# A change to a kernel

A Trainium2 kernel in raw Bass. Each change is traced through the code before it is run; then its result is given, and at the end why.

## The inputs

From the reference program:

~~~python
D_MODEL = 1024
BATCH = 1
SEQ = 256
DEPTH = 2
HEAD_DIM = 64
ROT_DIM = HEAD_DIM // 4
ROPE_THETA = 500000.0
NORM_EPS = 1e-6
Q_BLOCK = 128
D_FF = 2816
NEG_INF = -1e30
A_GROUPS = 4
A_CHUNK = 128
A_WIDTH = A_GROUPS * HEAD_DIM
B_HEADS = 12
B_KV_HEADS = 3
B_WIDTH = B_HEADS * HEAD_DIM
B_KV_WIDTH = B_KV_HEADS * HEAD_DIM
CMP_LEN = 32
CMP_STRIDE = 16
CMP_HIDDEN = 256
SLC_BLOCK = 64
SLC_TOPN = 8
WINDOW = 512
N_BRANCH = 3
FORCE_SCORE = 1e4
C_HEADS = 8
C_WIDTH = C_HEADS * HEAD_DIM
IDX_HEADS = 4
IDX_DIM = 32
IDX_ROT = IDX_DIM // 4
DSA_TOPK = 256
D_HEADS = 8
D_WIDTH = D_HEADS * HEAD_DIM
MOBA_BLOCK = 256
MOBA_TOPK = 3
EVEN_SPLITS = (2 * A_WIDTH, B_WIDTH) + (B_KV_WIDTH,) * 6 + (B_HEADS * N_BRANCH,)
ODD_SPLITS = (C_WIDTH, HEAD_DIM, HEAD_DIM, IDX_HEADS * IDX_DIM, IDX_DIM, IDX_HEADS, D_WIDTH, D_WIDTH, D_WIDTH)
EVEN_IN = sum(EVEN_SPLITS)
ODD_IN = sum(ODD_SPLITS)
MIX_OUT = A_WIDTH + B_WIDTH
N_EVEN = (DEPTH + 1) // 2
N_ODD = DEPTH // 2
DEPTH_2 = 1
def setup_inputs(seed=0):
    out = dict(first_inputs(seed))
    for name, value in second_inputs(seed + 1).items():
        if name != "x":
            out[name + "_2"] = value
    return out
def setup_inputs(seed=0):
    import zlib
    import numpy as np
    out = dict(_drawn_inputs(seed))
    spreads = {}
    factors = {'ev_cmp_pos_k': 4.312,
     'g_mix_2': 3.409,
     'w1_2': 3.445,
     'w2_2': 3.109,
     'a0_2': 3.999,
     'k_k_2': 62.1,
     'k_a_2': 2.902,
     'lnx_g_2': 58.16,
     'lnx_b_2': 40.218,
     'b_rgate_2': 34.49,
     'b_igate_2': 18.587,
     'g_ffn_2': 2.749,
     'b_rg_2': 6.04,
     'b_re_2': 27.786,
     'g_final_2': 28.014,
     'conv_b_2': 7.695,
     'b_ada_f_2': 3.105}
    for name, (base, spread) in spreads.items():
        noise = np.random.default_rng([zlib.crc32(name.encode()), seed]).standard_normal(out[name].shape)
        drawn = base * np.exp(spread * noise) if base else spread * noise
        out[name] = jnp.asarray(drawn.astype(out[name].dtype))
    for name, factor in factors.items():
        out[name] = (out[name] * factor).astype(out[name].dtype)
    return out
~~~

## The kernel

This version passes the check below. Parts that the changes do not touch are left out, as marked.

~~~python
from contextlib import ExitStack
import numpy as np
import concourse.bass as bass
from concourse import mybir
ALU = mybir.AluOpType
ACT = mybir.ActivationFunctionType
F32 = mybir.dt.float32
F32R = mybir.dt.float32r
I32 = mybir.dt.int32
U32 = mybir.dt.uint32
AX = mybir.AxisListType
P = 128
T = 256
# ... lines 14 to 102 left out
    def wait_ge(self, sem, value):
        if self.seen.get(id(sem), 0) < value:
            self.seen[id(sem)] = value
            self.eng.wait_ge(sem, value)
    def up(self, sem):
        self.count[id(sem)] = self.count.get(id(sem), 0) + 1
        self.last = (sem, self.count[id(sem)])
        return sem, 1
    def own(self):
        if self.last is not None:
            self.wait_ge(*self.last)
# ... lines 114 to 119 left out
def split_tables(order):
    slots = [i for i, k in enumerate(order) if k[0] in SPLIT_TAGS]
    place, before, user, cyc = [], [], {}, 0
# ... lines 123 to 132 left out
def build(nc, W, S, K, XI, POS, OUT):
    with ExitStack() as ctx:
# ... lines 135 to 183 left out
        ps = ctx.enter_context(nc.psum_tensor("ps", [P, 8, 512], F32))
        d_pos, d_x, d_cons, d_cols, d_mats, d_out = signals("d_pos d_x d_cons d_cols d_mats d_out")
        d_ring = signals("d_ring0 d_ring1 d_ring2 d_ring3")
        (v_own,) = signals("v_own")
# ... lines 188 to 192 left out
        p_pt, v_z, a_z, p_hT, a_hT, v_hT = signals("p_pt v_z a_z p_hT a_hT v_hT")
        a_mk, p_s, v_nm, a_e, p_t, a_pt, v_pt, p_o, v_o, v_fin = signals("a_mk p_s v_nm a_e p_t a_pt v_pt p_o v_o v_fin")
        p_ot, a_oh, v_ol, p_pr = signals("p_ot a_oh v_ol p_pr")
        g_kv, g_ms, p_kt, a_kt, v_kt, a_uv = signals("g_kv g_ms p_kt a_kt v_kt a_uv")
        a_hid, p_hid, p_kc, p_vb = signals("a_hid p_hid p_kc p_vb")
        p_sg, v_sg, a_gate, p_cs, v_cm, a_ce, v_cp = signals("p_sg v_sg a_gate p_cs v_cm a_ce v_cp")
        p_ct, a_ct, p_co, v_co = signals("p_ct a_ct p_co v_co")
# ... lines 200 to 207 left out
        (v_ev,) = signals("v_ev")
# ... lines 209 to 212 left out
        def C(n, a=None, b=None):
            o, w = COFF[n]
            a, b = (0, w) if a is None else (a, b)
            return cols[:, o + a:o + b]
        def KC(n, a=None, b=None):
            o, w = KOFF[n]
            a, b = (0, w) if a is None else (a, b)
            return cons[:, o + a:o + b]
        ident = KC("ident")
# ... lines 222 to 404 left out
        def act_late_norm(act, q, tag, x, gain, before=(), between=(), columns=False):
# ... lines 406 to 431 left out
        def dve_late_norm(v, q, tag, before=(), between=(), columns=False):
# ... lines 433 to 460 left out
        def pe_units(pe, q, tag, gu_bank, out_bank):
            n, h0, nb = 11, half0(tag), 3
# ... lines 463 to 506 left out
        def act_units(act, q, tag, extra=None):
            n, h0, d0 = 11, half0(tag), down0(tag)
# ... lines 509 to 520 left out
        def dve_units(v, q, tag, extra=None):
            n, h0, d0 = 11, half0(tag), down0(tag)
# ... lines 523 to 581 left out
        def dve_tables(v, q):
# ... lines 583 to 595 left out
            v.tensor_scalar(kk_, kk_, MAGIC, None, ALU.subtract).then_inc(*q.up(v_own))
# ... lines 597 to 611 left out
        def dve_softplus(v, q):
# ... lines 613 to 620 left out
            v.reciprocal(sp[:, 3], sp[:, 3]).then_inc(*q.up(v_own))
# ... lines 622 to 638 left out
        def act_softplus(act, q):
            q.wait_ge(v_tab, 2)
            act.activation(sp[:, 2], sp[:, 1], ACT.Exp, scale=-1.0).then_inc(*q.up(a_tab))
# ... lines 642 to 663 left out
        def act_proj_tok(act, q, tag, ncol, Z):
            n0 = at[(tag, 0, 0)]
            for g in range(5):
# ... lines 667 to 670 left out
                act.activation(Z[:, 1, 512 * g:512 * g + w], ps[:, (2 * g + 1) % 8, 0:w], ACT.Copy, scale=RC[:, 1:2]).then_inc(*q.up(a_z))
# ... lines 672 to 682 left out
        def copied(q, g):
            q.wait_ge(*((v_hT, (g + 1) // 2) if g % 2 else (a_hT, g // 2 + 1)))
        def pairs(Z, c0, n):
            return [Z[:, th, c0 + 128 * p:c0 + 128 * p + 128] for th in range(2) for p in range(n)]
        def twice(Z, c0, n, w=64):
            return [Z[:, th, c0 + w * h:c0 + w * h + w] for h in range(n) for th in range(2)]
        def pe_heads(pe, q, blocks, g0, banks, rows=128):
            for i in range(0, len(blocks), 4):
                g, b = g0 + i // 4, banks[(i // 4) % 2]
                if i >= 8:
                    copied(q, g - 2)
                for w, z in enumerate(blocks[i:i + 4]):
                    hd_ = z.shape[-1]
                    for r in range(0, rows, hd_):
                        o = ps[r:r + hd_, b, w * 128:(w + 1) * 128]
                        m = pe.matmul(o, z, ident, start=True, stop=True) if r else pe.transpose(o, z, ident)
                m.then_inc(*q.up(p_hT))
        def copy_heads(eng, q, dst, n, g0, banks, parity, rows=128):
            for i in range(0, n, 4):
                g, b = g0 + i // 4, banks[(i // 4) % 2]
                if g % 2 != parity:
                    continue
                q.wait_ge(p_hT, g + 1)
                o = dst[:, i:min(i + 4, n), :]
                s = ps[0:rows, b, 0:128 * min(4, n - i)].rearrange("d (h t) -> d h t", t=128)
                if parity:
                    eng.tensor_copy(o, s).then_inc(*q.up(v_hT))
                else:
                    eng.activation(o, s, ACT.Copy).then_inc(*q.up(a_hT))
        def dve_rope(v, q, Z, c0, nh, hd, half, tmp, done):
            zv = Z[:, :, c0:c0 + nh * hd].rearrange("p a (h d) -> p a h d", d=hd)
            x1, x2 = zv[:, :, :, 0:half], zv[:, :, :, half:2 * half]
            step = 8 // half
            sh = [P, 2, nh, half]
            co = cosT.rearrange("p (a f s) -> p a f s", a=2, s=step)[:, :, :, 0].unsqueeze(2).broadcast_to(sh)
            sn = sinT.rearrange("p (a f s) -> p a f s", a=2, s=step)[:, :, :, 0].unsqueeze(2).broadcast_to(sh)
            n = 2 * nh * half
            t1 = tmp[:, 0:n].rearrange("p (a h f) -> p a h f", a=2, h=nh)
            t2 = tmp[:, n:2 * n].rearrange("p (a h f) -> p a h f", a=2, h=nh)
            q.wait_ge(a_tab, 3)
            q.own()
            v.tensor_tensor(t1, x1, sn, ALU.mult).then_inc(*q.up(v_own))
            v.tensor_tensor(t2, x2, sn, ALU.mult).then_inc(*q.up(v_own))
            q.own()
            v.tensor_tensor(x1, x1, co, ALU.mult).then_inc(*q.up(v_own))
            v.tensor_tensor(x2, x2, co, ALU.mult).then_inc(*q.up(v_own))
            q.own()
            v.tensor_tensor(x1, x1, t2, ALU.subtract).then_inc(*q.up(v_own))
            v.tensor_tensor(x2, x2, t1, ALU.add).then_inc(*q.up(done))
        SB = SQ[:, :, :].rearrange("p (a b) t -> p a (b t)", a=2)
        stats = small[:, 200:344].rearrange("p (i n) -> p i n", n=12)
        mkI, mkC, mkS = MK[:, 0:128], MK[:, 128:256], MK[:, 256:640]
        def act_masks(act, q):
            act.activation(mkI, ident, ACT.Copy).then_inc(*q.up(a_mk))
            act.activation(mkC, KC("madd0"), ACT.Copy).then_inc(*q.up(a_mk))
        def item_blocks(th):
            return [(r, kb) for r in range(4) for kb in range(th + 1)]
        def chunks_to(items, i):
            return sum(1 + it[1] for it in items[:i + 1])
        def seconds_to(items, i):
            return sum(it[1] for it in items[:i + 1])
        def score_bank(i, b, nk):
            return ps[:, 2 * (i % 2) + b, 0:2 * nk].rearrange("p (n k) -> p n k", n=2)
        def pe_scores(pe, q, items, i, i0, first):
            br, th, heads, qT, kT, V, mask = items[i]
            nk = 128 * (th + 1)
            if i == 0:
                first(q)
            if i >= 2:
                q.wait_ge(a_e, i0 + i - 1)
# ... lines 753 to 757 left out
            for b in range(2):
                m = pe.matmul(score_bank(i, b, nk)[:, :, c0:nk], mkI, mk.unsqueeze(1).broadcast_to([P, 2, nk - c0]), start=False, stop=True, skip_group_check=True)
            m.then_inc(*q.up(p_s))
        def dve_scores(v, q, items, i, i0):
            nk = 128 * (items[i][1] + 1)
            sview = ps[:, 2 * (i % 2):2 * (i % 2) + 2, 0:2 * nk].rearrange("p b (n k) -> p b n k", n=2)
            q.wait_ge(p_s, i0 + i + 1)
            q.own()
            v.tensor_reduce(stats[:, i, 0:4].rearrange("p (n b) -> p b n", b=2), sview, AX.X, ALU.max).then_inc(*q.up(v_own))
            q.own()
            v.tensor_scalar(stats[:, i, 0:4], stats[:, i, 0:4], -0.125, None, ALU.mult).then_inc(*q.up(v_nm))
        def act_exp(act, q, items, i, i0, ch0):
            nk = 128 * (items[i][1] + 1)
            sbv = SB[:, i % 2, 0:4 * nk].rearrange("p (h k) -> p h k", h=4)
            q.wait_ge(v_nm, i0 + i + 1)
            if i >= 2:
                q.wait_ge(p_t, ch0 + chunks_to(items, i - 2))
            for r in range(4):
                m = act.activation(sbv[:, r, :], score_bank(i, r % 2, nk)[:, r // 2, :], ACT.Exp, bias=stats[:, i, r:r + 1], scale=0.125, accum_out=stats[:, i, 4 + r:5 + r])
            m.then_inc(*q.up(a_e))
        def pe_turn(pe, q, items, i, i0, s0):
            th = items[i][1]
            nk = 128 * (th + 1)
            sbv = SB[:, i % 2, 0:4 * nk].rearrange("p (h k) -> p h k", h=4)
            blk = item_blocks(th)
            q.wait_ge(a_e, i0 + i + 1)
            for c in range(0, len(blk), 4):
                if c == 0 and i:
# ... lines 786 to 791 stand in the diff
        def act_turn(act, q, items, i, i0, ch0, PT):
            q.wait_ge(p_t, ch0 + chunks_to(items, i - 1) + 1)
            if i >= 2:
                q.wait_ge(p_o, i0 + i - 1)
            act.activation(PT[:, i % 2, 0:512], ps[:, 4, :], ACT.Copy).then_inc(*q.up(a_pt))
        def dve_turn(v, q, items, i, i0, ch0, PT):
            if items[i][1] == 0:
                return
            q.wait_ge(p_t, ch0 + chunks_to(items, i))
# ... lines 801 to 815 stand in the diff
                    m = pe.matmul(ps[:, ob, r * 64:(r + 1) * 64], PT[:, i % 2, w * 128:(w + 1) * 128], V(h, kb), start=kb == 0, stop=kb == th)
            m.then_inc(*q.up(p_o))
        def dve_outs(v, q, items, i, i0, finish):
            q.wait_ge(a_e, i0 + i + 1)
# ... lines 820 to 827 stand in the diff
                    pe_scores(pe, q, items, i + 1, i0, first)
                if 0 <= i < n:
# ... lines 830 to 842 stand in the diff
                if i + 1 < n:
                    dve_scores(v, q, items, i + 1, i0)
                if 0 <= i < n:
                    dve_turn(v, q, items, i, i0, ch0, PT)
                next(side, None)
                if i >= 1:
                    dve_outs(v, q, items, i - 1, i0, finish)
                next(side, None)
        def pe_proj_out(pe, q, s, O, done):
            q.wait_ge(*done)
            for n in range(4):
                for w in range(4):
                    th, k = divmod(4 * n + w, 8)
                    m = pe.transpose(ps[:, n, w * 128:(w + 1) * 128], O[:, th, k * 128:(k + 1) * 128], ident)
                m.then_inc(*q.up(p_ot))
# ... lines 858 to 860 left out
        def act_proj_out(act, q, s):
            for n in range(4):
                oh, ol, x = o_parts(n)
                q.wait_ge(p_ot, 4 * s + n + 1)
                act.activation(oh, x, ACT.Copy).then_inc(*q.up(a_oh))
        def dve_proj_out(v, q, s):
            for n in range(4):
                oh, ol, x = o_parts(n)
                q.wait_ge(a_oh, 4 * s + n + 1)
                v.tensor_tensor(ol, x, oh.bitcast(F32), ALU.subtract).then_inc(*q.up(v_ol))
# ... lines 871 to 895 left out
        eZ = get(2 * 2468).rearrange("p (a n) -> p a n", a=2)
        get = carve((0, 2048), (RB, NAR - 640), (2048, 4096))
        eO = get(2 * 1024).rearrange("p (a n) -> p a n", a=2)
        QN = get(1536).rearrange("p (n t) -> p n t", n=12)
        kv2 = get(2 * 2 * 192 * 2).rearrange("p (a w h c d) -> p a w h c d", a=2, w=2, h=3, c=2)
        kct = get(2 * 3 * T).rearrange("p (w h t) -> p w h t", w=2, h=3)
        blk = get(2 * 16 * 45).rearrange("p (w l h n) -> p w l h n", w=2, l=16, h=3)
        uv = get(2 * 512).rearrange("p (a n) -> p a n", a=2)
        eTmp = get(2 * 576)
        hd = get(2 * 3 * 128).rearrange("p (c g r n) -> p c g r n", c=2, g=3, r=4)
        VB = get(3 * 256).rearrange("p (g r d) -> p g r d", g=3, r=4)
        pc = get(2 * 12 * 32).rearrange("p (a h n) -> p a h n", a=2, h=12)
        hid = get(2 * 2 * 45).rearrange("p (w c n) -> p w c n", w=2, c=2)
        hidt = get(2 * 256).rearrange("p (w n) -> p w n", w=2)
        KCB = get(96)[:, 0:90].rearrange("p (g b n) -> p g b n", g=3, b=2)
        eQT = get(1536).rearrange("p (n t) -> p n t", n=12)
        eKT = get(1536).rearrange("p (n t) -> p n t", n=12)
# ... lines 913 to 918 stand in the diff
        sw = C("sgu_wT").rearrange("p (g t) -> p g t", g=4)
        gv = gts.rearrange("p a (h r) -> p a h r", r=3)
        Ob = eO[:, :, 256:1024].rearrange("p a (h d) -> p a h d", h=12)
        cst = small[:, 128:200].rearrange("p (k a h) -> p k a h", k=3, a=2)
        def causal_of(mixer):
            def causal(q, th):
                q.wait_ge(a_mk, 2 * mixer + 2)
                return mkC, 128 * th
            return causal
        even_items = [(br, th, [4 * g + r for r in range(4)],
# ... lines 929 to 950 stand in the diff
                    q.wait_ge(*ring_at(i))
                    m = pe.matmul(ps[0:45, 4 + w, 0:256], blk[:, w, lp].rearrange("p h n -> p (h n)"),
# ... lines 953 to 1008 stand in the diff
            for w in range(2):
# ... lines 1010 to 1042 stand in the diff
                    base = kct[:, w, h, :]
                    lo8 = base.rearrange("p (n l c) -> p l n c", n=16, c=2)[:, 0:8, 0:15, 0]
                    hi8 = base.rearrange("p (n l c) -> p l n c", n=16, c=2)[:, 0:8, 1:16, 0]
                    pv = C(pn).unsqueeze(2)
                    q.wait_ge(a_kt, 3 * w + h + 1)
# ... lines 1048 to 1055 stand in the diff
                q.own()
                v.tensor_tensor_reduce(out=SQ[:, a, :], in0=vS[:, a, :], in1=vS[:, a, :], scale=1.0, scalar=0.0,
                                       op0=ALU.mult, op1=ALU.add, accum_out=ssq[:, a:a + 1]).then_inc(*q.up(v_own))
            q.own()
            v.tensor_scalar(ssq, ssq, 1.0 / 256, 1e-6, ALU.mult, ALU.add).then_inc(*q.up(v_ev))
            q.wait_ge(a_uv, 2)
            v.reciprocal(ssq, ssq).then_inc(*q.up(v_own))
            q.own()
# ... lines 1064 to 1128 stand in the diff
                for w in range(2):
                    src = eZ[:, a, 1664 + 192 * w:1664 + 192 * (w + 1)].rearrange("p (h d) -> p h d", h=3)
                    pool.tensor_copy(kv2[:, a, w], src.unsqueeze(2).broadcast_to([P, 3, 2, 64])).then_inc(*q.up(g_kv))
            pool.memset(VB, 0.0).then_inc(*q.up(g_ms))
            pool.memset(pc, 0.0).then_inc(*q.up(g_ms))
            pool.memset(KCB, 0.0).then_inc(*q.up(g_ms))
# ... lines 1135 to 1140 left out
        oQD, oKD, oQC = [get(8 * 128).rearrange("p (n t) -> p n t", n=8) for _ in range(3)]
# ... lines 1142 to 1157 left out
        for br in (1, 0):
            for th in range(2):
                for g in range(2):
                    heads = [4 * g + r for r in range(4)]
                    if br == 0:
# ... lines 1163 to 1169 left out
        def pe_odd(pe, q):
            z_done(q, 1)
            q.wait_ge(v_rope2, 1)
            pe_heads(pe, q, [oZ[:, th, 2176 + 64 * p:2240 + 64 * p] for th in range(2) for p in range(2)] + twice(oZ, 2304, 1, 32), 9, [0, 1], 64)
            q.wait_ge(v_rope2, 2)
            pe_heads(pe, q, pairs(oZ, 576, 4), 11, [2, 3])
            pe_heads(pe, q, pairs(oZ, 1088, 4), 13, [4, 5])
            copied(q, 9)
            copied(q, 10)
            pe_heads(pe, q, pairs(oZ, 0, 4), 15, [0, 1])
            copied(q, 11)
            pe_heads(pe, q, twice(oZ, 512, 1), 17, [2, 2])
# ... lines 1182 to 1189 left out
            def first(q):
# ... lines 1191 to 1201 left out
        def dve_odd(v, q):
# ... lines 1203 to 1212 left out
            for th in range(2):
# ... lines 1214 to 1226 left out
                v.tensor_tensor(w_, w_, KC("madd%d" % th), ALU.add).then_inc(*q.up(v_own))
            def topk():
                for th in range(2):
# ... lines 1230 to 1240 left out
                    v.tensor_tensor(ms, w_, KC("madd%d" % th), ALU.add).then_inc(*q.up(v_ix))
                    if th == 1:
                        yield
            def finish(v, q, item, o, r):
                br, th, heads = item[0], item[1], item[2]
                h0 = heads[0] + 8 * br
                v.tensor_tensor(Oh[:, th, h0:h0 + 4, :], o, r.unsqueeze(2).broadcast_to([P, 4, 64]), ALU.mult).then_inc(*q.up(v_o))
            dve_attention(v, q, odd_items, ITEMS0, CHUNKS0, oPT, finish, topk())
        get = carve((4096, RB + 4096))
        RKV = get(12 * T).rearrange("p (c t) -> p c t", c=12)
# ... lines 1251 to 1313 left out
        def act_win2(act, q):
            n0 = at[("win2", 0)]
            for g in range(18):
                pv = ps[:, g % 4, :].rearrange("p (c t) -> p c t", c=2)
# ... lines 1318 to 1320 left out
                if g >= 8:
                    q.wait_ge(p_w2, g + 1)
                    if g >= 10:
                        q.wait_ge(v_sh, 3)
                        q.wait_ge(v_cv, 2)
                        act.activation(SG[:, c - 20:c - 18, :], pv, ACT.Sigmoid).then_inc(*q.up(a_w2))
                    else:
                        act.activation(GB[:, c - 16:c - 14, :], pv, ACT.Gelu_apprx_tanh).then_inc(*q.up(a_w2))
        def dve_win2(v, q):
            n0 = at[("win2", 0)]
            for g in range(18):
                pv = ps[:, g % 4, :].rearrange("p (c t) -> p c t", c=2)
# ... lines 1333 to 1335 left out
                if g < 8:
                    q.wait_ge(p_w2, g + 1)
                    v.tensor_copy(RKV[:, c:c + 2, :] if g < 6 else XB[:, c - 12:c - 10, 3:T + 3], pv).then_inc(*q.up(v_w2))
                if g in (6, 7, 8):
                    n = g - 6
                    X = RKV[:, 4 * n:4 * n + 4, :]
                    q.own()
                    v.tensor_tensor(SG[:, 12:16, 1:T], X[:, :, 0:T - 1], X[:, :, 1:T], ALU.subtract).then_inc(*q.up(v_own))
                    v.tensor_scalar(SG[:, 12:16, 0:1], X[:, :, 0:1], -1.0, None, ALU.mult).then_inc(*q.up(v_own))
# ... lines 1345 to 1381 left out
        def pe_second(pe, q):
# ... lines 1383 to 1424 left out
            for h in range(8):
                r0, c = 64 * (h % 2), h // 2
# ... lines 1427 to 1471 left out
            for h in range(8):
                r0, c = 64 * (h % 2), h // 2
# ... lines 1474 to 1493 left out
            for h in range(8):
                r0, c = 64 * (h % 2), h // 2
                m = pe.matmul(ps[r0:r0 + 64, 6, c * 64:c * 64 + 64], TM["b"][:, 0, c, r0:r0 + 64], SA[:, 0, h, :], start=False, stop=True, skip_group_check=True)
            m.then_inc(*q.up(p_un))
            for h in range(8):
                r0, c = 64 * (h % 2), h // 2
# ... lines 1500 to 1504 left out
            for h in range(8):
                r0, c = 64 * (h % 2), h // 2
# ... lines 1507 to 1509 left out
            for h in range(8):
                r0, c = 64 * (h % 2), h // 2
# ... lines 1512 to 1872 left out
        def dve_routing(v, q):
# ... lines 1874 to 1916 left out
            v.tensor_reduce(st8[:, 4, :], t1, AX.X, ALU.max).then_inc(*q.up(v_own))
            v.tensor_reduce(st8[:, 5, :], t1, AX.X, ALU.add).then_inc(*q.up(v_own))
            q.own()
            v.tensor_tensor(st8[:, 5, :], st8[:, 5, :], st8[:, 4, :], ALU.subtract).then_inc(*q.up(v_own))
# ... lines 1921 to 1932 left out
            v.tensor_tensor(ELf, ELf, M8[:, :, 0:1].broadcast_to([P, 2, 32]), ALU.subtract).then_inc(*q.up(v_own))
# ... lines 1934 to 1941 left out
            v.tensor_reduce(st8[:, 1, :], eg, AX.X, ALU.add).then_inc(*q.up(v_own))
            q.own()
            v.reciprocal(st8[:, 1, :], st8[:, 1, :]).then_inc(*q.up(v_own))
# ... lines 1945 to 1948 left out
            v.tensor_reduce(st8[:, 2, :], ELf, AX.X, ALU.add).then_inc(*q.up(v_own))
            sorted_low(5)
            q.own()
            v.reciprocal(st8[:, 2, :], st8[:, 2, :]).then_inc(*q.up(v_own))
# ... lines 1953 to 1956 left out
            v.tensor_tensor(ELf, ELf, st8[:, 2, :].unsqueeze(2).broadcast_to([P, 2, 32]), ALU.mult).then_inc(*q.up(v_mr))
            sorted_low(7)
        def dve_masks(v, q):
# ... lines 1960 to 1973 left out
            v.tensor_tensor(A2, blocks, first_.unsqueeze(1).broadcast_to([P, 4, 32]), ALU.is_equal).then_inc(*q.up(v_own))
# ... lines 1975 to 1979 left out
            v.tensor_tensor(S1, S1, experts.unsqueeze(1).broadcast_to([P, 3, 32]), ALU.mult).then_inc(*q.up(v_own))
            q.own()
            v.tensor_reduce(eb, S1, AX.X, ALU.add).then_inc(*q.up(v_own))
            v.tensor_reduce(M[:, 0:32], A2.rearrange("p j n -> p n j"), AX.X, ALU.add).then_inc(*q.up(v_own))
            v.tensor_reduce(M[:, 32:35], A1[:, 1:4], AX.X, ALU.add).then_inc(*q.up(v_own))
# ... lines 1985 to 1998 left out
        def act_expert_split(act, q, n):
# ... lines 2000 to 2002 left out
            for c in range(2):
                s = slice(c * 1024, c * 1024 + 1024)
                act.activation(h[:, s], ring[:, i % RING, s], ACT.Copy).then_inc(*q.up(a_wh))
# ... lines 2006 to 2067 left out
        def act_experts(act, q):
            for u in range(PASSES + 2):
# ... lines 2070 to 2077 left out
                if 0 <= i < PASSES:
# ... lines 2079 to 2081 left out
                    act.activation(acc[:, i % 2, :], ps[:, 2, (i % 2) * 256:(i % 2) * 256 + 256], ACT.Copy).then_inc(*q.up(a_ah))
                if u == 0:
                    for b in range(2):
                        q.wait_ge(p_mr, 6)
                        act.activation(GT[:, 512 * b:512 * b + 512], ps[:, 6 + b, :], ACT.Copy).then_inc(*q.up(a_mr))
                if u + 1 < N_EXP:
# ... lines 2088 to 2094 left out
                    act.activation(XW[:, w % 2, :], XS[:, bass.ds(j, 1), :, :].rearrange("p j h n -> p (j h n)"), ACT.Copy).then_inc(*q.up(a_xw))
                if u + 2 < PASSES:
                    act_expert_split(act, q, 2 * u + 4)
                if u >= PASSES - 2:
# ... lines 2099 to 2102 left out
                    act.activation(XS[:, j, 0, :], OA[:, j, :], ACT.Copy).then_inc(*q.up(a_os))
# ... lines 2104 to 2113 left out
        def dve_experts(v, q):
            for u in range(PASSES + 2):
# ... lines 2116 to 2128 left out
                if u >= PASSES - 2:
                    j = u - PASSES + 2
                    q.wait_ge(a_os, j + 1)
                    v.tensor_tensor(XS[:, j, 1, :], OA[:, j, :], XS[:, j, 0, :].bitcast(F32), ALU.subtract).then_inc(*q.up(v_os))
# ... lines 2133 to 2157 left out
            return (s + 3,) if tag == "f2_0" else (s + 3, s + 4, s + 5)
        def none(b):
            return ()
        def tensor_program(pe):
            q = Line(pe)
            pe_units(pe, q, "f1_0", none, none)
# ... lines 2164 to 2170 stand in the diff
            pe_units(pe, q, "f1_1", lambda b: [(v_mul, 44)], lambda b: [xr("f2_0")(b)])
            q.wait_ge(v_mod, 22)
            pe_proj_tok(pe, q, "odin", 2340, lambda b: [xr("f1_1")(b) if b < 4 else (v_mul, 66) if b < 7 else (a_rms, 5)])
            pe_odd(pe, q)
            pe_proj_out(pe, q, 1, oO, (v_o, 20))
            pe_proj_res(pe, q, "odout", 4, (v_ol, 8), lambda b: [{4: (a_pt, 20), 5: (v_pt, 10)}.get(b, (v_o, 20))])
# ... lines 2177 to 2185 left out
        def scalar_program(act):
            q = Line(act)
            act.dma_start(cols[:, 0:NC0], S[:, 0:NC0]).then_inc(d_cols, 16)
            act.dma_start(pos[:, :], POS).then_inc(d_pos, 16)
            act.dma_start(cons[:, :], K).then_inc(d_cons, 16)
            act_late_norm(act, q, "f1_0", lambda i: (d_x, 16), C("n1_0"), before=(0, 1), between=(2,))
            act_split(act, q, 3, 4)
            act_units(act, q, "f1_0", act_tables)
# ... lines 2194 to 2200 stand in the diff
            act_late_norm(act, q, "f2_0", xr("evout"), C("n2_0"))
            act_units(act, q, "f2_0")
            act_late_norm(act, q, "f1_1", xr("f2_0"), C("n1_1"), between=tail("f2_0"))
            act_units(act, q, "f1_1", act_softplus)
            act_late_norm(act, q, "nm_1", xr("f1_1"), C("nm_1"), between=tail("f1_1"), columns=True)
            act_proj_tok(act, q, "odin", 2340, oZ)
            act_odd(act, q)
            q.wait_ge(v_o, 20)
# ... lines 2209 to 2226 left out
        def vector_program(v):
# ... lines 2228 to 2231 left out
            dve_late_norm(v, q, "f1_0", before=(0, 1), between=(2,))
# ... lines 2233 to 2237 left out
            dve_proj_tok(v, q, "evin", 2468, eZ)
# ... lines 2239 to 2437 left out
~~~

## The check

Each version is built for the chip and then run in the instruction-level simulator with its race detector on. The run must end, and the outputs must be finite and agree with the reference within bounds. A version can fail by a data race, a semaphore race, a deadlock, NaN or inf, wrong values, a read of memory that it has not written, or a refusal by the build. The simulator fills memory that was never written with NaN and refuses most reads of bytes that still belong to an earlier tile.

## Change 1, to the kernel above

~~~diff
--- before.py
+++ after.py
@@ -786,6 +786,8 @@
                     q.wait_ge(a_pt, i0 + i)
                 if c and i:
                     q.wait_ge(v_pt, s0 + seconds_to(items, i - 1))
+                if c and not i0:
+                    q.wait_ge(v_cm, 2)
                 for w, (r, kb) in enumerate(blk[c:c + 4]):
                     m = pe.transpose(ps[:, 4 + c // 4, w * 128:(w + 1) * 128], sbv[:, r, kb * 128:(kb + 1) * 128], ident)
                 m.then_inc(*q.up(p_t))
@@ -801,15 +803,17 @@
             if i >= 2:
                 q.wait_ge(p_o, i0 + i - 1)
             v.tensor_copy(PT[:, i % 2, 512:1024], ps[:, 5, :]).then_inc(*q.up(v_pt))
+        def out_bank(i, i0):
+            return 6 + i % 2 if i0 else 6
         def pe_outs(pe, q, items, i, i0, s0, PT):
             br, th, heads, qT, kT, V, mask = items[i]
             blk = item_blocks(th)
-            ob = 6 + i % 2
+            ob = out_bank(i, i0)
             q.wait_ge(a_pt, i0 + i + 1)
             if th:
                 q.wait_ge(v_pt, s0 + seconds_to(items, i))
-            if i >= 2:
-                q.wait_ge(v_o, i0 + i - 1)
+            if i >= 2 or (i and not i0):
+                q.wait_ge(v_o, i0 + i - 1 if i0 else i)
             for r, h in enumerate(heads):
                 for kb in range(th + 1):
                     w = blk.index((r, kb))
@@ -820,8 +824,8 @@
             v.reciprocal(stats[:, i, 8:12], stats[:, i, 4:8]).then_inc(*q.up(v_own))
             q.own()
             q.wait_ge(p_o, i0 + i + 1)
-            finish(v, q, items[i], ps[:, 6 + i % 2, 0:256].rearrange("p (h d) -> p h d", h=4), stats[:, i, 8:12])
-        def pe_attention(pe, q, items, i0, s0, PT, first):
+            finish(v, q, items[i], ps[:, out_bank(i, i0), 0:256].rearrange("p (h d) -> p h d", h=4), stats[:, i, 8:12])
+        def pe_attention(pe, q, items, i0, s0, PT, first, side=iter(())):
             n = len(items)
             for i in range(-1, n + 1):
                 if i + 1 < n:
@@ -830,13 +834,15 @@
                     pe_turn(pe, q, items, i, i0, s0)
                 if i >= 1:
                     pe_outs(pe, q, items, i - 1, i0, s0, PT)
-        def act_attention(act, q, items, i0, ch0, PT):
+                next(side, None)
+        def act_attention(act, q, items, i0, ch0, PT, side=iter(())):
             n = len(items)
             for i in range(-1, n + 1):
                 if 0 <= i < n:
                     act_turn(act, q, items, i, i0, ch0, PT)
                 if i + 1 < n:
                     act_exp(act, q, items, i + 1, i0, ch0)
+                next(side, None)
         def dve_attention(v, q, items, i0, ch0, PT, finish, side=iter(())):
             n = len(items)
             for i in range(-1, n + 1):
@@ -913,6 +919,7 @@
         gts = get(72).rearrange("p (a n) -> p a n", a=2)
         pct = get(2 * 3 * 128).rearrange("p (a g t) -> p a g t", a=2, g=3)
         ePT = get(2048).rearrange("p (a n) -> p a n", a=2)
+        ctmp = eTmp[:, 0:512].rearrange("p (h d) -> p h d", h=8)
         otmp = get(256).rearrange("p (h d) -> p h d", h=4)
         vS = uv[:, :, 256:512]
         ssq = small[:, 100:102]
@@ -929,22 +936,152 @@
                        lambda h, th=th: eQT[64 * (h % 2):64 * (h % 2) + 64, 6 * th + h // 2, :],
                        lambda h, n, br=br: eKT[64 * (h % 2):64 * (h % 2) + 64, 6 * br + 2 * (h // 4):6 * br + 2 * (h // 4) + n, :],
                        lambda h, kb, br=br: eZ[:, kb, 2048 + 192 * br + 64 * (h // 4):2048 + 192 * br + 64 * (h // 4) + 64], causal_of(0))
-                      for br in range(2) for th in range(2) for g in range(3)]
+                      for th in range(2) for br in range(2) for g in range(3)]
+        def pe_even_side(pe, q):
+            for w in range(2):
+                q.wait_ge(a_hid, 2)
+                for c in range(2):
+                    m = pe.transpose(ps[:, (7, 5)[w], 45 * c:45 * c + 45], hidt[0:45, w, c * 128:(c + 1) * 128], ident[0:45, 0:45])
+                m.then_inc(*q.up(p_hid))
+            yield
+            q.wait_ge(v_ev, 6)
+            for r0 in (0, 64):
+                for c in range(2):
+                    m = pe.matmul(ps[r0:r0 + 64, 7, 0:45], C("w2k", 64 * c, 64 * c + 64), hid[:, 0, c, :], start=c == 0, stop=c == 1)
+            m.then_inc(*q.up(p_kc))
+            yield
+            q.wait_ge(v_ev, 8)
+            for g in range(3):
+                for c in range(2):
+                    m = pe.matmul(ps[:, 5, g * 64:(g + 1) * 64], hd[:, c, g].rearrange("p r n -> p (r n)"), C("w2v", 64 * c, 64 * c + 64), start=c == 0, stop=c == 1)
+            m.then_inc(*q.up(p_vb))
+            for a in range(2):
+                q.wait_ge(v_ev, (7, 9)[a])
+                for g in range(4):
+                    m = pe.matmul(ps[:, (7, 5)[a], g * 64:(g + 1) * 64], sw[:, g, :], vS[:, a, g * 64:(g + 1) * 64], start=True, stop=True)
+                m.then_inc(*q.up(p_sg))
+                yield
+            for a in range(2):
+                q.wait_ge(v_sg, a + 1)
+                for p in range(6):
+                    m = pe.matmul(ps[:, (7, 5)[a], p * 30:(p + 1) * 30], QN[:, 6 * a + p, :], KCB[:, p // 2].rearrange("p b n -> p (b n)"), start=True, stop=True)
+                m.then_inc(*q.up(p_cs))
+                yield
+            yield
+            for a in range(2):
+                q.wait_ge(v_cp, 2)
+                if a:
+                    q.wait_ge(v_co, 2)
+                for g in range(3):
+                    m = pe.transpose(ps[:, 7, g * 128:(g + 1) * 128], pc[:, a, 4 * g:4 * g + 4, :].rearrange("p h n -> p (h n)"), ident)
+                m.then_inc(*q.up(p_ct))
+                yield
+                q.wait_ge(a_ct, a + 1)
+                for gs in ((0, 1), (2,)):
+                    if gs == (2,):
+                        q.wait_ge(v_co, 2 * a + 1)
+                    for g in gs:
+                        m = pe.matmul(ps[:, 7, (g % 2) * 256:(g % 2) * 256 + 256], pct[:, a, g, :], VB[:, g].rearrange("p r d -> p (r d)"), start=True, stop=True)
+                    m.then_inc(*q.up(p_co))
+                    yield
+        def act_even_side(act, q):
+            for _ in range(5):
+                yield
+            for a in range(2):
+                pv = pc[:, a, :, 0:15]
+                q.wait_ge(v_cm, a + 1)
+                act.activation(pv, pv, ACT.Exp).then_inc(*q.up(a_ce))
+                yield
+            for a in range(2):
+                q.wait_ge(p_ct, a + 1)
+                act.activation(pct[:, a], ps[:, 7, 0:384].rearrange("p (g t) -> p g t", g=3), ACT.Copy).then_inc(*q.up(a_ct))
+                yield
+                yield
+                yield
+        def dve_even_side(v, q):
+            for w in range(2):
+                q.wait_ge(p_hid, w + 1)
+                v.tensor_copy(hid[:, w], ps[:, (7, 5)[w], 0:90].rearrange("p (c n) -> p c n", c=2)).then_inc(*q.up(v_ev))
+            yield
+            q.wait_ge(p_kc, 1)
+            q.wait_ge(g_ms, 3)
+            for b in range(2):
+                ins = v.tensor_copy(KCB[64 * b:64 * b + 64, :, b, :], ps[64 * b:64 * b + 64, 7, 0:45].rearrange("p (g n) -> p g n", g=3))
+            ins.then_inc(*q.up(v_ev))
+            q.wait_ge(v_ev, 6)
+            for c in range(2):
+                ins = v.tensor_copy(hd[:, c, :, :, 0:15], hid[:, 1, c, :].rearrange("p (g n) -> p g n", g=3).unsqueeze(2).broadcast_to([P, 3, 4, 15]))
+            ins.then_inc(*q.up(v_ev))
+            yield
+            q.wait_ge(p_vb, 1)
+            for r in range(4):
+                ins = v.tensor_copy(VB[32 * r:32 * r + 32, :, r, :], ps[32 * r:32 * r + 32, 5, 0:192].rearrange("p (g d) -> p g d", g=3))
+            ins.then_inc(*q.up(v_ev))
+            yield
+            for a in range(2):
+                q.wait_ge(p_sg, a + 1)
+                for g in range(4):
+                    ins = v.scalar_tensor_tensor(out=eO[:, a, g * 64:(g + 1) * 64], in0=ps[:, (7, 5)[a], g * 64:(g + 1) * 64], scalar=C("sgu_b", g, g + 1),
+                                                 in1=uv[:, a, g * 64:(g + 1) * 64], op0=ALU.add, op1=ALU.mult)
+                ins.then_inc(*q.up(v_sg))
+                yield
+            def before(a):
+                pv = pc[:, a, :, 0:15]
+                q.wait_ge(p_cs, a + 1)
+                v.scalar_tensor_tensor(out=pv, in0=ps[:, (7, 5)[a], 0:180].rearrange("p (h n) -> p h n", h=12), scalar=0.125,
+                                       in1=KC("cmadd", 15 * a, 15 * a + 15).unsqueeze(1).broadcast_to([P, 12, 15]), op0=ALU.mult, op1=ALU.add).then_inc(*q.up(v_own))
+                q.own()
+                v.tensor_reduce(cst[:, 0, a, :], pv, AX.X, ALU.max).then_inc(*q.up(v_own))
+                q.own()
+                v.tensor_tensor(pv, pv, cst[:, 0, a, :].unsqueeze(2).broadcast_to([P, 12, 15]), ALU.subtract).then_inc(*q.up(v_cm))
+            def behind(a):
+                pv = pc[:, a, :, 0:15]
+                q.wait_ge(a_ce, a + 1)
+                v.tensor_reduce(cst[:, 1, a, :], pv, AX.X, ALU.add).then_inc(*q.up(v_own))
+                q.own()
+                v.reciprocal(cst[:, 1, a, :], cst[:, 1, a, :]).then_inc(*q.up(v_own))
+                q.own()
+                q.wait_ge(a_gate, 1)
+                v.tensor_tensor(cst[:, 1, a, :], cst[:, 1, a, :], gv[:, a, :, 0], ALU.mult).then_inc(*q.up(v_own))
+                q.own()
+                v.tensor_tensor(pv, pv, KC("cm01", 15 * a, 15 * a + 15).unsqueeze(1).broadcast_to([P, 12, 15]), ALU.mult).then_inc(*q.up(v_cp))
+            before(0)
+            yield
+            behind(0)
+            before(1)
+            yield
+            behind(1)
+            yield
+            yield
+            for a in range(2):
+                for n, (h0, h1) in enumerate(((0, 8), (8, 12))):
+                    q.wait_ge(p_co, 2 * a + n + 1)
+                    q.own()
+                    v.tensor_tensor(ctmp[:, 0:h1 - h0, :], ps[:, 7, 0:64 * (h1 - h0)].rearrange("p (h d) -> p h d", d=64),
+                                    cst[:, 1, a, h0:h1].unsqueeze(2).broadcast_to([P, h1 - h0, 64]), ALU.mult).then_inc(*q.up(v_co))
+                    q.own()
+                    v.tensor_tensor(Ob[:, a, h0:h1], Ob[:, a, h0:h1], ctmp[:, 0:h1 - h0, :], ALU.add).then_inc(*q.up(v_own))
+                    q.own()
+                    yield
+                if a == 0:
+                    yield
         def pe_even(pe, q):
             z_done(q, 0)
             pe_heads(pe, q, pairs(eZ, 512, 6), 0, [0, 1])
             q.wait_ge(g_kv, 4)
-            for w in range(2):
-                for h in range(3):
-                    i = 3 * w + h
-                    if i >= 2:
-                        q.wait_ge(a_kt, i - 1)
-                        q.wait_ge(v_kt, i - 1)
-                    for a in range(2):
-                        m = pe.transpose(ps[:, 2 + i % 2, a * 128:(a + 1) * 128], kv2[:, a, w, h].rearrange("p c d -> p (c d)"), ident)
-                    m.then_inc(*q.up(p_kt))
+            for i in range(6):
+                for a in range(2):
+                    m = pe.transpose(ps[:, 2 + i, a * 128:(a + 1) * 128], kv2[:, a, i // 3, i % 3].rearrange("p c d -> p (c d)"), ident)
+                m.then_inc(*q.up(p_kt))
+            q.wait_ge(v_ev, 1)
+            copied(q, 1)
+            copied(q, 2)
+            pe_heads(pe, q, pairs(eZ, 512, 6), 3, [0, 1])
+            q.wait_ge(a_kt, 2)
+            q.wait_ge(v_kt, 2)
+            pe_heads(pe, q, twice(eZ, 1280, 6), 6, [2, 3])
             q.wait_ge(d_mats, 16)
-            q.wait_ge(v_ev, 1)
+            q.wait_ge(v_ev, 2)
             for w, tag in enumerate(("cmpk", "cmpv")):
                 for lp in range(16):
                     i = order.index((tag, lp // 8))
@@ -953,56 +1090,11 @@
                                   ring[:, i % RING, :].rearrange("p (l n) -> p l n", l=8)[:, lp % 8, :], start=lp == 0, stop=lp == 15)
                     if lp % 8 == 7:
                         m.then_inc(*q.up(p_raw))
-            q.wait_ge(a_hid, 2)
-            for w in range(2):
-                for c in range(2):
-                    m = pe.transpose(ps[:, 6 + w, 45 * c:45 * c + 45], hidt[0:45, w, c * 128:(c + 1) * 128], ident[0:45, 0:45])
-                m.then_inc(*q.up(p_hid))
-            q.wait_ge(v_ev, 6)
-            for r0 in (0, 64):
-                for c in range(2):
-                    m = pe.matmul(ps[r0:r0 + 64, 4, 0:45], C("w2k", 64 * c, 64 * c + 64), hid[:, 0, c, :], start=c == 0, stop=c == 1)
-            m.then_inc(*q.up(p_kc))
-            q.wait_ge(v_ev, 8)
-            for g in range(3):
-                for c in range(2):
-                    m = pe.matmul(ps[:, 5, g * 64:(g + 1) * 64], hd[:, c, g].rearrange("p r n -> p (r n)"), C("w2v", 64 * c, 64 * c + 64), start=c == 0, stop=c == 1)
-            m.then_inc(*q.up(p_vb))
-            q.wait_ge(v_ev, 2)
-            copied(q, 1)
-            copied(q, 2)
-            pe_heads(pe, q, pairs(eZ, 512, 6), 3, [0, 1])
-            q.wait_ge(a_kt, 6)
-            q.wait_ge(v_kt, 6)
-            pe_heads(pe, q, twice(eZ, 1280, 6), 6, [2, 3])
             q.wait_ge(v_ev, 4)
-            for a in range(2):
-                for g in range(4):
-                    m = pe.matmul(ps[:, 6 + a, g * 64:(g + 1) * 64], sw[:, g, :], vS[:, a, g * 64:(g + 1) * 64], start=True, stop=True)
-                m.then_inc(*q.up(p_sg))
-            q.wait_ge(v_ev, 7)
-            q.wait_ge(v_ev, 9)
-            for a in range(2):
-                for p in range(6):
-                    m = pe.matmul(ps[:, 4 + a, p * 30:(p + 1) * 30], QN[:, 6 * a + p, :], KCB[:, p // 2].rearrange("p b n -> p (b n)"), start=True, stop=True)
-                m.then_inc(*q.up(p_cs))
-            for a in range(2):
-                q.wait_ge(v_cp, 2)
-                q.wait_ge(v_sg, a + 1)
-                for g in range(3):
-                    m = pe.transpose(ps[:, 6 + a, g * 128:(g + 1) * 128], pc[:, a, 4 * g:4 * g + 4, :].rearrange("p h n -> p (h n)"), ident)
-                m.then_inc(*q.up(p_ct))
-                q.wait_ge(a_ct, a + 1)
-                if a:
-                    q.wait_ge(v_co, a)
-                for g in range(3):
-                    m = pe.matmul(ps[:, 4 + g // 2, (g % 2) * 256:(g % 2) * 256 + 256], pct[:, a, g, :], VB[:, g].rearrange("p r d -> p (r d)"), start=True, stop=True)
-                m.then_inc(*q.up(p_co))
             def first(q):
-                for g in range(4, 9):
+                for g in range(3, 9):
                     copied(q, g)
-                q.wait_ge(v_co, 2)
-            pe_attention(pe, q, even_items, 0, 0, ePT, first)
+            pe_attention(pe, q, even_items, 0, 0, ePT, first, pe_even_side(pe, q))
         def act_even(act, q):
             copy_heads(act, q, QN, 12, 0, [0, 1], 0)
             act_masks(act, q)
@@ -1010,33 +1102,29 @@
                 for h in range(3):
                     i = 3 * w + h
                     q.wait_ge(p_kt, i + 1)
-                    act.activation(kct[0:64, w, h, :], ps[0:64, 2 + i % 2, 0:T], ACT.Copy).then_inc(*q.up(a_kt))
+                    q.wait_ge(v_kt, i + 1)
+                    act.activation(kct[0:64, w, h, :], ps[0:64, 2 + i, 0:T], ACT.Copy).then_inc(*q.up(a_kt))
+            copy_heads(act, q, eQT, 12, 3, [0, 1], 0)
             z_done(q, 0)
             act.activation(uv, eZ[:, :, 0:512], ACT.Gelu_apprx_tanh).then_inc(*q.up(a_uv))
+            copy_heads(act, q, eKT, 12, 6, [2, 3], 0)
             q.wait_ge(v_ev, 3)
             act.activation(ssq, ssq, ACT.Sqrt).then_inc(*q.up(a_uv))
+            act.activation(gts, eZ[:, :, 2432:2468], ACT.Sigmoid).then_inc(*q.up(a_gate))
             for w in range(2):
                 q.wait_ge(p_raw, 2 * w + 2)
                 act.activation(hidt[0:45, w, :], ps[0:45, 4 + w, 0:256], ACT.Gelu_apprx_tanh).then_inc(*q.up(a_hid))
-            copy_heads(act, q, eQT, 12, 3, [0, 1], 0)
-            copy_heads(act, q, eKT, 12, 6, [2, 3], 0)
-            act.activation(gts, eZ[:, :, 2432:2468], ACT.Sigmoid).then_inc(*q.up(a_gate))
-            for a in range(2):
-                pv = pc[:, a, :, 0:15]
-                q.wait_ge(v_cm, a + 1)
-                act.activation(pv, pv, ACT.Exp).then_inc(*q.up(a_ce))
-            for a in range(2):
-                q.wait_ge(p_ct, a + 1)
-                act.activation(pct[:, a], ps[:, 6 + a, 0:384].rearrange("p (g t) -> p g t", g=3), ACT.Copy).then_inc(*q.up(a_ct))
-            act_attention(act, q, even_items, 0, 0, ePT)
+            act_attention(act, q, even_items, 0, 0, ePT, act_even_side(act, q))
         def dve_even(v, q):
             z_done(q, 0)
             copy_heads(v, q, QN, 12, 0, [0, 1], 1)
+            q.wait_ge(p_hT, 3)
+            dve_rope(v, q, eZ, 512, 18, 64, 8, eTmp, v_ev)
             for w in range(2):
                 for h in range(3):
                     i = 3 * w + h
                     q.wait_ge(p_kt, i + 1)
-                    v.tensor_copy(kct[64:128, w, h, 0:T - 1], ps[64:128, 2 + i % 2, 1:T]).then_inc(*q.up(v_kt))
+                    v.tensor_copy(kct[64:128, w, h, 0:T - 1], ps[64:128, 2 + i, 1:T]).then_inc(*q.up(v_kt))
             q.own()
             for w, pn in enumerate(("pos_k", "pos_v")):
                 for h in range(3):
@@ -1048,8 +1136,8 @@
                     v.tensor_tensor(blk[:, w, 0:8, h, :], lo8, pv[:, 0:8].broadcast_to([P, 8, 15]), ALU.add)
                     ins = v.tensor_tensor(blk[:, w, 8:16, h, :], hi8, pv[:, 8:16].broadcast_to([P, 8, 15]), ALU.add)
             ins.then_inc(*q.up(v_ev))
-            copied(q, 2)
-            dve_rope(v, q, eZ, 512, 18, 64, 8, eTmp, v_ev)
+            copy_heads(v, q, eQT, 12, 3, [0, 1], 1)
+            copy_heads(v, q, eKT, 12, 6, [2, 3], 1)
             v.memset(hd, 0.0).then_inc(*q.up(v_own))
             q.wait_ge(a_uv, 1)
             for a in range(2):
@@ -1064,65 +1152,25 @@
             for a in range(2):
                 v.scalar_tensor_tensor(out=vS[:, a, :], in0=vS[:, a, :], scalar=ssq[:, a:a + 1], in1=C("sgu_n"), op0=ALU.mult, op1=ALU.mult).then_inc(*q.up(v_own))
             v.tensor_tensor(sw, sw, KC("triT").unsqueeze(1).broadcast_to([P, 4, 128]), ALU.mult).then_inc(*q.up(v_ev))
-            for w in range(2):
-                q.wait_ge(p_hid, w + 1)
-                v.tensor_copy(hid[:, w], ps[:, 6 + w, 0:90].rearrange("p (c n) -> p c n", c=2)).then_inc(*q.up(v_ev))
-            q.wait_ge(p_kc, 1)
-            q.wait_ge(g_ms, 3)
-            for b in range(2):
-                ins = v.tensor_copy(KCB[64 * b:64 * b + 64, :, b, :], ps[64 * b:64 * b + 64, 4, 0:45].rearrange("p (g n) -> p g n", g=3))
-            ins.then_inc(*q.up(v_ev))
-            q.wait_ge(v_ev, 6)
-            for c in range(2):
-                ins = v.tensor_copy(hd[:, c, :, :, 0:15], hid[:, 1, c, :].rearrange("p (g n) -> p g n", g=3).unsqueeze(2).broadcast_to([P, 3, 4, 15]))
-            ins.then_inc(*q.up(v_ev))
-            q.wait_ge(p_vb, 1)
-            q.wait_ge(g_ms, 2)
-            for g in range(3):
-                for r in range(4):
-                    ins = v.tensor_copy(VB[32 * r:32 * r + 32, g, r, :], ps[32 * r:32 * r + 32, 5, g * 64:(g + 1) * 64])
-            ins.then_inc(*q.up(v_ev))
-            copy_heads(v, q, eQT, 12, 3, [0, 1], 1)
-            copy_heads(v, q, eKT, 12, 6, [2, 3], 1)
-            for a in range(2):
-                q.wait_ge(p_sg, a + 1)
-                for g in range(4):
-                    ins = v.scalar_tensor_tensor(out=eO[:, a, g * 64:(g + 1) * 64], in0=ps[:, 6 + a, g * 64:(g + 1) * 64], scalar=C("sgu_b", g, g + 1),
-                                                 in1=uv[:, a, g * 64:(g + 1) * 64], op0=ALU.add, op1=ALU.mult)
-                ins.then_inc(*q.up(v_sg))
-            for a in range(2):
-                pv = pc[:, a, :, 0:15]
-                ma = KC("cmadd", 15 * a, 15 * a + 15).unsqueeze(1).broadcast_to([P, 12, 15])
-                m01 = KC("cm01", 15 * a, 15 * a + 15).unsqueeze(1).broadcast_to([P, 12, 15])
-                q.wait_ge(p_cs, a + 1)
-                v.scalar_tensor_tensor(out=pv, in0=ps[:, 4 + a, 0:180].rearrange("p (h n) -> p h n", h=12), scalar=0.125, in1=ma,
-                                       op0=ALU.mult, op1=ALU.add).then_inc(*q.up(v_own))
-                q.own()
-                v.tensor_reduce(cst[:, 0, a, :], pv, AX.X, ALU.max).then_inc(*q.up(v_own))
-                q.own()
-                v.tensor_tensor(pv, pv, cst[:, 0, a, :].unsqueeze(2).broadcast_to([P, 12, 15]), ALU.subtract).then_inc(*q.up(v_cm))
-                q.wait_ge(a_ce, a + 1)
-                v.tensor_reduce(cst[:, 1, a, :], pv, AX.X, ALU.add).then_inc(*q.up(v_own))
-                q.own()
-                v.reciprocal(cst[:, 1, a, :], cst[:, 1, a, :]).then_inc(*q.up(v_own))
-                q.own()
-                q.wait_ge(a_gate, 1)
-                v.tensor_tensor(cst[:, 1, a, :], cst[:, 1, a, :], gv[:, a, :, 0], ALU.mult).then_inc(*q.up(v_own))
-                q.own()
-                v.tensor_tensor(pv, pv, m01, ALU.mult).then_inc(*q.up(v_cp))
-            for a in range(2):
-                ov = ps[:, 4:6, :].rearrange("p b (h d) -> p (b h) d", d=64)[:, 0:12, :]
-                q.wait_ge(p_co, a + 1)
-                v.tensor_tensor(Ob[:, a], ov, cst[:, 1, a, :].unsqueeze(2).broadcast_to([P, 12, 64]), ALU.mult).then_inc(*q.up(v_co))
             def finish(v, q, item, o, r):
                 br, th, heads = item[0], item[1], item[2]
                 v.tensor_tensor(r, r, gv[:, th, heads[0]:heads[0] + 4, 1 + br], ALU.mult).then_inc(*q.up(v_own))
                 q.own()
-                v.tensor_tensor(otmp, o, r.unsqueeze(2).broadcast_to([P, 4, 64]), ALU.mult).then_inc(*q.up(v_o))
-                q.own()
                 z = Ob[:, th, heads[0]:heads[0] + 4, :]
-                v.tensor_tensor(z, z, otmp, ALU.add).then_inc(*q.up(v_fin))
-            dve_attention(v, q, even_items, 0, 0, ePT, finish)
+                if br == 0:
+                    v.tensor_tensor(z, o, r.unsqueeze(2).broadcast_to([P, 4, 64]), ALU.mult).then_inc(*q.up(v_o))
+                else:
+                    v.tensor_tensor(otmp, o, r.unsqueeze(2).broadcast_to([P, 4, 64]), ALU.mult).then_inc(*q.up(v_o))
+                    q.own()
+                    v.tensor_tensor(z, z, otmp, ALU.add).then_inc(*q.up(v_fin))
+            steps = dve_even_side(v, q)
+            def every_other():
+                while True:
+                    next(steps, None)
+                    yield
+                    yield
+            q.wait_ge(a_gate, 1)
+            dve_attention(v, q, even_items, 0, 0, ePT, finish, every_other())
         def pool_even(pool, q):
             z_done(q, 0)
             for a in range(2):
@@ -2164,7 +2212,7 @@
             q.wait_ge(v_mod, 2)
             pe_proj_tok(pe, q, "evin", 2468, lambda b: [xr("f1_0")(b) if b < 4 else (v_mul, 22) if b < 7 else (a_rms, 2)])
             pe_even(pe, q)
-            pe_proj_out(pe, q, 0, eO, (v_fin, 12))
+            pe_proj_out(pe, q, 0, eO, (v_fin, 6))
             pe_proj_res(pe, q, "evout", 4, (v_ol, 4), lambda b: [{4: (a_pt, 12), 5: (v_pt, 6)}.get(b, (v_o, 12))])
             pe_units(pe, q, "f2_0", lambda b: [xr("evout")(b - 4)], lambda b: [(v_ol, b + 1)])
             q.wait_ge(v_mod, 12)
@@ -2194,7 +2242,7 @@
             act_late_norm(act, q, "nm_0", xr("f1_0"), C("nm_0"), between=tail("f1_0"), columns=True)
             act_proj_tok(act, q, "evin", 2468, eZ)
             act_even(act, q)
-            q.wait_ge(v_fin, 12)
+            q.wait_ge(v_fin, 6)
             act_split(act, q, 43)
             act_proj_out(act, q, 0)
             act_split(act, q, 44, 45, 46, 47, 48, 49)
~~~

### Trace

1. The diff in order.
 - `pe_turn`: for `c and not i0`, adds a wait `v_cm` ≥ 2 before bank 5 is written.
 - `out_bank`: bank 6 only in the even mixer. `pe_outs` waits `v_o` ≥ i when i ≥ 1.
 - `pe_attention`, `act_attention`: a `side` generator, one `next` per trip.
 - `ctmp`: aliases `eTmp[:, 0:512]`.
 - `even_items`: th is now outermost, 12 items.
 - Three side generators use banks 7 and 5.
 - `pe_even`: six pairs of kT transposes in banks 2..7; eQT heads in 0,1; eKT heads in 2,3; raw matmuls in 4,5.
 - `act_even`, `dve_even`: reordered; the kct copy on Activation waits `v_kt`; rope now comes before the blk build.
 - `finish`: br 0 writes, br 1 adds; `v_fin` ends at 6.

2. `v_ev` numbering. Rope's last instruction gives 1, blk's last gives 2, `tensor_scalar(ssq…)` 3, the sw multiply 4, hid copies 5 and 6, KCB 7, hd 8, VB 9. The PE waits 1 before rotated eQT, 2 before raw, 4 before attention, 6 before w2k, 8 before w2v. In the sgu loop `(7, 9)[a]` gives 7 then 9. Activation waits `v_ev` 3 for the Sqrt. All agree with the new order.

3. `p_hT` groups: QN 0..2, eQT 3..5, eKT 6..8. In `copied`, odd g waits `v_hT` ≥ (g+1)//2 and even g waits `a_hT` ≥ g//2+1. For eQT the PE waits `copied(1)` and `copied(2)`; bank 0 was used by g=0 and g=2, and `pe_heads` at i=8 waited `copied(0)`. Banks 0 and 1 are free. The eKT heads use banks 2,3, freed by `a_kt` ≥ 2 and `v_kt` ≥ 2 (i=0,1). On Vector, `q.wait_ge(p_hT, 3)` before rope ensures the unrotated QN transposes have read eZ. Does rope touch what Pool copies? Rope covers columns 512..1664; kv2 reads 1664 onward. Disjoint.

4. Does the kT stage deadlock? The PE issues six pairs of transposes in banks 2..7 with no copy wait. Before that, `z_done(q, 0)` must have freed those banks; its body is left out, but it names the projection's completion, which every eZ reader relies on. Activation order is QN even groups, masks, then kct after `v_kt` i+1. Vector reaches kct after rope, and rope needs `p_hT` 3 (which needs `copied(0)` by Activation). No cycle. Vector and Activation reads of one bank are at partitions 64–127 and 0–63, so also separate quadrants.

5. Then the PE waits `v_ev` 1, transposes eQT g=3,4,5; g=5 waits `copied(3)` by Vector. Vector is in kct copies, then blk waits `a_kt` 1..6, then copies eQT odd groups (3, 5). Group 3 copy needs only p_hT 4. Activation after kct copies g=4, uv Gelu, then g=6, 8; Vector g=7. Group 8 waits `copied(6)` on Activation. No cycle. Raw: `v_ev` 2 follows the blk build, whose `a_kt` waits cover up to 6; `a_kt` 6 follows `v_kt` 6. Banks 4 and 5 (i=2,3) are thereby read out before raw writes them, and 6, 7 too.

6. Activation's Sqrt waits `v_ev` 3, produced after Vector's eKT copies; Vector's g=7 needs p_hT 8, issued before raw. The sw multiply follows the reciprocal after `a_uv` 2. The PE waits `v_ev` 4 before attention. Closed.

7. Bank 7 and 5 chain, PE trips t = -1, 0, …. Trip -1: scores(0), side step A: transposes hidt to 7 (w=0) and 5 (w=1), after `a_hid` 2, so Activation has finished reading raw bank 5. Trip 0: scores(1), turn(0), side B: `v_ev` 6, kc to bank 7. Item 0 has th=0, so blk has 4 entries and only bank 4. Trip 1: scores(2), turn(1), outs(0) in bank 6, side: vb to bank 5 after `v_ev` 8; then sgu a=0 into bank 7 after `v_ev` 7, KCB's copy out of 7. Trip 2: sgu a=1 into bank 5 after `v_ev` 9 (VB). Trip 3: cs a=0 into 7 after `v_sg` 1. Trip 4: cs a=1 into 5 after `v_sg` 2. Trip 5: blank. Trip 6: ct a=0 in bank 7.

8. Items 0..5 are th=0; item 6 is th=1. `pe_turn(6)` at trip 6 writes bank 5 after `v_cm` 2. `v_cm` 2 follows the max and subtraction, after the scalar_tensor_tensor read of bank 5. But is the DVE there before `pe_turn(6)`? `every_other` runs one step, then yields twice; `dve_attention` calls `next(side)` twice per trip. The first `next` runs a step, yield; the second returns at the second yield; the third loops. So one step per trip, in the first slot (after dve_turn, before dve_outs).

9. DVE steps: trip -1 hid; 0 KCB, hd; 1 VB; 2 sgu 0; 3 sgu 1; 4 before(0); 5 behind(0), before(1); 6 behind(1); 7 blank; 8 blank?. Check: after behind(1) `yield` ends trip 6; the next `yield` ends trip 7; trip 8 runs a=0 n=0. Recounting sgu: the VB step yields after trip 1; loop a=0 at trip 2, a=1 at trip 3; before(0) trip 4. PE issues sgu 0 in trip 1, sgu 1 in trip 2, cs0 in trip 3, cs1 in trip 4. In trip 2 of DVE, p_sg 1 needs PE trip 1. Good.

10. Deadlock tests. PE trip 0 side waits `v_ev` 6 from DVE trip -1: needs p_hid from PE trip -1, and DVE trip -1 first does dve_scores(0), p_s 1 given. PE trip 1 side waits `v_ev` 8, DVE trip 0: scores(1), fine. PE trip 2 side waits `v_ev` 9, DVE trip 1: scores(2), and PE issued scores(2) in trip 1. PE trip 2's outs(1) waits `v_o` ≥ 1: DVE's outs(0) in trip 1, needing p_o 1 from PE trip 1. PE trip 3 side `v_sg` 1: DVE trip 2, needs scores(3), PE trip 2. PE trip 4 `v_sg` 2: DVE trip 3. PE trip 6 turn(6) needs `v_cm` 2 at DVE trip 5: behind(0) waits `a_ce` 1, Activation.

11. Activation sides: trips -1..3 blank (five yields), trip 4 Exp a=0 after `v_cm` 1 (DVE trip 4), trip 5 Exp a=1, `v_cm` 2. Activation trip 4 does turn(4), exp(5): needs v_nm 6, DVE trip 4's dve_scores before its side. Good. DVE trip 5: scores(6) needs PE trip 5's p_s, which waits a_e 5 at most; behind(0) needs a_ce 1 at Activation trip 4. PE trip 6: scores(7) waits a_e 6 (Activation trip 4). No cycle.

12. PE trip 6 side: `v_cp` 2, DVE trip 6 behind(1), needing `a_ce` 2. DVE trip 6 first runs scores(7) and dve_turn(6): p_t from turn(6), already issued before the side. Good; the bank 7 write is also behind DVE's trip-4 read of cs 0. PE trip 7: `a_ct` 1, co gs=(0,1) into bank 7 columns 0..511. Activation trip 6: ct 0. Its trip 6 exp(7) needs v_nm 8 from DVE trip 6, before the side. PE trip 8: `v_co` 1, from DVE trip 8; DVE trip 8 does scores(9) (PE trip 8, before side), turn(8). Fine. gs=(2,) to columns 0..255, p_co 2. DVE trip 9 reads n=1: columns 0..255, heads 8..11. PE trip 9: a=1, `v_co` 2 from DVE trip 9: scores(10), turn(9), issued earlier in PE trip 9. Good. PE trip 10: `a_ct` 2; Activation: ct a=0 trip 6, three yields cover 6,7,8, ct a=1 trip 9. PE trip 11: `v_co` 3, DVE: a=0 n=0 trip 8, n=1 trip 9, blank trip 10, a=1 n=0 trip 11. PE trip 11 holds that after outs(10); DVE trip 11 has no scores(12), turn(11) issued. PE trip 12: outs(11) only. DVE trip 12: n=1. The range ends at n=12. All steps finish.

13. Does the compressed branch add to an initialised `Ob`? For a=0 at trip 8, z for th=0 br=0 was written by items 0..2 in outs at trips 1..3. For a=1, th=1 br=0 items are 6,7,8, finished at trips 7,8,9; the side adds at trips 11, 12. Good. The br=1 additions: items 9..11 at trips 10..12. Is Ob ordered on Vector? Item 11 (heads 8..11) adds in trip 12 after the side's `q.own()`; item 10 at trip 11 adds heads 4..7 after the side add of 0..7, with `q.own()` following it. In `dve_outs` the own waits stand.

14. The final wait `v_fin` 6: item 11's add is the last instruction and Vector's side add precedes it with a waited `v_own`. PE and Activation see it transitively. `v_o` totals 12, once per item, matching `(v_o, 12)`. On PE, `v_o` ≥ i with `pe_outs` item i: bank 6 was read by item i-1. Good. Odd uses i0 nonzero.

15. ctmp shares eTmp; rope finished long before on Vector with `v_ev` 1, and `q.own()` stands in between; otmp is separate. Does `q.own()` cover v_ev 1? Later own waits follow in-order completions on one engine. `copy_heads` into KCB, VB with memset: `g_ms` 3 is waited before KCB and covers VB and pc. hd memset at `v_own` precedes the hd copy, with later own waits.

16. The VB copy now uses `ps[32r:32r+32, 5, 0:192]` as (g d) into `VB[32r.., :, r, :]`, the same values. Gate: `a_gate` is waited before attention. Activation table order only moves. dve_softmax stats: `stats[:, i]` with i up to 11, 12×12=144 columns, unchanged.

17. The remaining suspicion is semaphore aliasing: `p_raw` counts, `p_hid` per w, all single-producer. The DVE read of `hid` for the PE is behind `v_ev` 6. pc Exp in place: `v_cm` waits; behind waits `a_ce`. ms pads to zero. `eQT` aliasing via carve is unchanged in layout; hidt, hid, ctmp live ranges move, but each `get` is distinct in the printed region.

18. Forecast: no fault found. The riskiest new access is `pe_turn(6)` into bank 5 while the compressed scores sit there; `if c and not i0: q.wait_ge(v_cm, 2)` closes it. Left-out lines (`pe_scores` 753–757, `z_done`) remain a small risk.

Verdict before the run: it passes the check (chance of passing: 80 in 100).

### Result

The version passed the check. It also gave the right result on a Trainium2 chip.

## Why change 1 passed

A near version failed with a data race:

~~~text
PsumBankConflict: PSUM bank conflict (core 0): PE WRITE(ps) and the earlier DVE READ(ps) both use PSUM bank 5, partitions 0-31, and nothing orders them: the earlier instruction is DVE instruction #394 and engine PE is only synchronized with DVE instructions through #389.
[cut]
~~~

From that version to this one:

~~~diff
--- before.py
+++ after.py
@@ -787,4 +787,6 @@
                 if c and i:
                     q.wait_ge(v_pt, s0 + seconds_to(items, i - 1))
+                if c and not i0:
+                    q.wait_ge(v_cm, 2)
                 for w, (r, kb) in enumerate(blk[c:c + 4]):
                     m = pe.transpose(ps[:, 4 + c // 4, w * 128:(w + 1) * 128], sbv[:, r, kb * 128:(kb + 1) * 128], ident)
~~~

Bank 5 is the weak point. In the even mixer it holds the second compressed-score block, `ps[:, (7, 5)[a], p * 30:(p + 1) * 30]` with a=1, which Vector reads in `before(1)`. Item 6, the first with th=1, is the first whose `pe_turn` writes `ps[:, 4 + c // 4, ...]` with c=4, also bank 5.

The other waits of that turn do not cover the read. `q.wait_ge(v_pt, s0 + seconds_to(items, i - 1))` asks for 0, since items 0 to 5 have th=0. `q.wait_ge(a_e, i0 + i + 1)` leads through `v_nm` only to `dve_scores` of item 6, which Vector issues before the side step that runs `behind(0)` and `before(1)`.

`q.wait_ge(v_cm, 2)` closes the gap: its increment is on the subtraction of `before(1)`, behind `q.own()` waits that follow the bank read.

The near version lacks only those two lines. Its message names a PE write and Vector read #394 in bank 5, with PE synchronised through #389. Likely #389 is the `v_nm` instruction; four instructions of `behind(0)` put the bank read fifth after it, which is #394.

The deciding rule comes from the message, and the PSUM page agrees: engines on one bank and quadrant must be ordered. The near version on a chip: not run.

The trace in hindsight. The forecast was right. Step 8 decided it, tying `pe_turn(6)` to `v_cm` 2 behind the bank 5 read; it did not show that the `a_e` and `v_pt` waits stop short, which the near message settles.

Step 9: "8 blank?" is false; of those two trips only trip 7 is blank, and trip 8 runs a=0, n=0, as that step's own check goes on to say. Step 15: "`copy_heads` into KCB, VB" is false; both are filled by `v.tensor_copy`. Step 16: "dve_softmax stats" is false; `dve_scores`, `act_exp` (through `accum_out`) and `dve_outs` fill them.

Step 4 rested on the left-out body of `z_done`, step 17 on the left-out `carve`. The pass settles, for this build, the left-out lines that step 18 doubted.

To carry over. When side work is interleaved into a pipeline and borrows a PSUM bank the main loop uses later, find the main loop's first write to that bank and check that one of its waits reaches the side work's last read, not merely an earlier instruction on the reading engine.
